# A change to a kernel

A Trainium2 kernel in raw Bass. Each change is traced through the code before it is run; then its result is given, and at the end why.

## The inputs

From the reference program:

~~~python
D_MODEL = 1024
BATCH = 1
SEQ = 256
DEPTH = 2
GRID_W = 64
CTX_LEN = 256
HEAD_DIM = 64
FOURIER_GROUPS = 4
FOURIER_GROUP_CH = 64
FOURIER_W = FOURIER_GROUPS * FOURIER_GROUP_CH
G_HEADS = 8
G_KV = 2
G_GROUP = G_HEADS // G_KV
W_HEADS = 4
W_KV = 2
W_GROUP = W_HEADS // W_KV
WINDOW = 128
Q_BLOCK = 128
N_BRANCH = 3
SPLIT_SIZES = (FOURIER_W,
               G_HEADS * HEAD_DIM, G_KV * HEAD_DIM, G_KV * HEAD_DIM,
               W_HEADS * HEAD_DIM, W_KV * HEAD_DIM, W_KV * HEAD_DIM,
               N_BRANCH * D_MODEL)
IN_W = sum(SPLIT_SIZES)
ROPE_THETA = 10000.0
N_EXPERTS = 16
CAPACITY_FACTOR = 2
EXPERT_FF = D_MODEL
EPS = 1e-6
NEG_INF = -1e30
DEPTH_2 = 1
CHUNK = 64
GLA_HEADS = 4
GLA_DK = 64
GLA_DV = 128
GLA_INNER = GLA_HEADS * GLA_DV
GLA_RANK = 16
GLA_GATE_NORM = 16.0
SSD_HEADS = 8
SSD_P = 64
SSD_N = 64
SSD_GROUPS = 2
SSD_INNER = SSD_HEADS * SSD_P
SSD_CONV_DIM = SSD_INNER + 2 * SSD_GROUPS * SSD_N
CONV_K = 3
D_MIX = GLA_INNER + SSD_INNER
def setup_inputs(seed=0):
    out = dict(first_inputs(seed))
    for name, value in second_inputs(seed + 1).items():
        if name != "x":
            out[name + "_2"] = value
    return out
def setup_inputs(seed=0):
    import zlib
    import numpy as np
    out = dict(_drawn_inputs(seed))
    spreads = {}
    factors = {'b_ada': 3.889,
     'norm1_g': 3.868,
     'q_norm_g': 8.0,
     'k_norm_g': 8.0,
     'sink': 8.0,
     'norm2_g': 2.735,
     'conv_b_2': 5.67,
     'gla_bg_f_2': 4.813,
     'gla_bg_b_2': 4.282,
     'd_skip_2': 4.48}
    for name, (base, spread) in spreads.items():
        noise = np.random.default_rng([zlib.crc32(name.encode()), seed]).standard_normal(out[name].shape)
        drawn = base * np.exp(spread * noise) if base else spread * noise
        out[name] = __import__('jax').numpy.asarray(drawn.astype(out[name].dtype))
    for name, factor in factors.items():
        out[name] = (out[name] * factor).astype(out[name].dtype)
    return out
~~~

## The kernel

This version passes the check below. Parts that the changes do not touch are left out, as marked.

~~~python
from contextlib import ExitStack
import numpy as np
import concourse.bass as bass
from concourse import mybir
F32 = mybir.dt.float32
ACT = mybir.ActivationFunctionType
ALU = mybir.AluOpType
AX = mybir.AxisListType.X
P = 128
D = 1024
KD = D // P
KH = KD // 2
SEQ = 256
TILES = 4
# ... lines 15 to 17 left out
HD = 64
EPS = 1e-6
# ... lines 20 to 28 left out
CONST = {}
def constants():
    parts, at = [], 0
    def put(name, a):
        nonlocal at
        a = np.asarray(a, np.float64).reshape(a.shape[0], -1)
        full = np.zeros((P, a.shape[1]))
# ... lines 36 to 42 left out
    norm = 1 / np.sqrt(SEQ * HD)
# ... lines 44 to 54 left out
    inv = np.float32(10000.0) ** (-np.arange(0, 32, 2, dtype=np.float32) / np.float32(32))
# ... lines 56 to 66 left out
        lev.append(((j >> l) == (i >> l)) & (((j // half) & 1) != ((i // half) & 1)))
# ... lines 68 to 74 stand in the diff
    last = {3: ((2, 2), None), 4: ((2, 3), None), 5: ((2, 4), (2, 3)), 6: ((2, 5), None), 7: (None, (2, 4))}
    return early, {0: first, 1: second, 2: last}
# ... lines 77 to 79 left out
    def step(self, name, k=1):
        self.n[name] = self.n.get(name, 0) + k
        return self.n[name]
class Slots:
    def __init__(self):
        self.turn, self.taken, self.holder = list(range(RING)), 0, {}
# ... lines 86 to 88 left out
        before = self.holder.get(r)
# ... lines 90 to 98 left out
def build(nc: bass.Bass, A, out):
    with ExitStack() as ctx:
# ... lines 101 to 109 left out
        S = Sems()
        X = sb("x_tokens", TILES, D)
        ring = sb("weight_ring", RING, SLOT)
        const = sb("const", sum(n for _, n in CONST.values()))
# ... lines 114 to 116 left out
        vec_in = sb("vec_in", 4, P)
        vecs = sb("vecs", 4, P)
        silu_pad = sb("silu_c", 78)
        silu_c = silu_pad[:, 0:48].rearrange("p (l k s) -> p l k s", l=3, k=KD)
        mod_cols = sb("mod_cols", 3 * 2, 2, KD, 2)
# ... lines 122 to 129 left out
        def bank_of(pool, n):
            return pool_banks[pool][(n - 1) % POOL]
# ... lines 132 to 146 left out
        zero = small[:, 0:1]
        flag, flag_a = small[:, 2:3], small[:, 3:4]
        ones = small[:, 1:2]
        ss, inv, rstd = small[:, 4:8], small[:, 8:12], small[:, 12:16]
        hT = area(0, KD, 512)
        xn = area(4096, TILES, D)
# ... lines 153 to 195 left out
        vec_loads = []
        for l in range(DEPTH):
            for at, ap in ((0, A["norm1_g"][l]), (8, A["norm2_g"][l]), (16, A["c"][0]), (24, A["c_ctx"]), (32, A["b_ada"][l])):
                n = ap.shape[0] // P
                vec_loads.append((vec_in[at:at + n, l, :], rows(ap)))
        for at, ap in ((0, A["norm_mix_pre_2"][0]), (8, A["norm_ffn_pre_2"][0]), (16, A["c_2"][0]), (24, A["c_ctx_2"]),
                       (32, A["b_mod_2"][0]), (80, A["conv_b_2"][0]), (86, A["gla_bg_f_2"][0]), (88, A["gla_bg_b_2"][0])):
            vec_loads.append((vec_in[at:at + ap.shape[0] // P, 2, :], rows(ap)))
        vec_loads.append((vec_in[0:54, 3, :], A["conv_w_2"][0].rearrange("y x (k p) -> (y x k) p", p=P)))
        VEC_ROWS = (80, 80, 90, 54)
        small_loads = ([], [])
        for l in range(DEPTH):
            small_loads[l].append((w_router[:, l, :, :], A["w_router"][l].rearrange("(p k) e -> p k e", p=P)))
            small_loads[l].append((qk_gain[:, l, 0, :], A["q_norm_g"][l].partition_broadcast(P)))
            small_loads[l].append((qk_gain[:, l, 1, :], A["k_norm_g"][l].partition_broadcast(P)))
# ... lines 211 to 217 stand in the diff
            low, high = b[:, 0:256], b[:, 256:512]
# ... lines 219 to 238 left out
        EARLY_STEPS, LATE_STEPS = mod_steps()
# ... lines 240 to 567 left out
                dve.tensor_tensor(X[:, t, :], xn[:, t, :], final_gain, ALU.mult).then_inc(S("dve_step"), 1)
# ... lines 569 to 575 left out
                dve.tensor_copy(x_raw[:, blk, :], b[:, :]).then_inc(S("freeD"), 1)
# ... lines 577 to 583 left out
                dve.tensor_scalar(xbc[:, blk, :], x_raw[:, blk, :], tap(1, 1), None, ALU.mult).then_inc(S("dve_step"), 1)
# ... lines 585 to 614 left out
            dve.tensor_scalar(dt_raw[0:16, :], b[0:16, :], dt_bias, None, ALU.add).then_inc(S("freeD"), 1)
# ... lines 616 to 620 left out
            dve.tensor_copy(lr_rows[0:32, :], b[0:32, :]).then_inc(S("freeD"), 1)
# ... lines 622 to 628 left out
                dve.tensor_scalar(qc[:, blk, :], b[:, 0:SEQ], SCALE, None, ALU.mult).then_inc(S("freeD"), 1)
# ... lines 630 to 633 left out
                dve.tensor_scalar(gates[:, n, :], b[:, :], vecs[:, 2, 86 + n:87 + n], None, ALU.add).then_inc(S("freeD"), 1)
# ... lines 635 to 641 left out
            dve.tensor_scalar(neg_a, neg_a, -1.0, None, ALU.mult).then_inc(S("dve_step"), 1)
            dve.wait_ge(S("dve_step"), due("dve_step"))
            dve.tensor_scalar(a_rows[0:16, :], dt_rows[0:16, :], neg_a, None, ALU.mult).then_inc(S("dve_step"), 1)
# ... lines 645 to 650 left out
                dve.tensor_tensor_scan(c[:, 1:257], a, a, 0.0, ALU.add, ALU.min).then_inc(S("dve_step"), 1)
                dve.wait_ge(S("dve_step"), due("dve_step"))
            lat, cx = cum_s[0:16, 0:257], cum_s[0:16, 257:514]
            dve.tensor_copy(decays[0:16, 0, :], lat[:, 1:257]).then_inc(S("dve_step"), 1)
            dve.wait_ge(S("dve_step"), due("dve_step"))
            dve.tensor_scalar(decays[0:16, 1, :], lat[:, 0:256], lat[:, 256:257], -1.0, ALU.subtract, ALU.mult).then_inc(S("dve_step"), 1)
            dve.wait_ge(S("dve_step"), due("dve_step"))
            dve.tensor_scalar(decays[0:16, 2, :], cx[:, 1:257], cx[:, 256:257], -1.0, ALU.subtract, ALU.mult).then_inc(S("dve_step"), 1)
            dve.wait_ge(S("dve_step"), due("dve_step"))
            dve.tensor_copy(decays[0:16, 3, :], cx[:, 0:256]).then_inc(S("dve_step"), 1)
# ... lines 661 to 664 left out
            dve.scalar_tensor_tensor(out=gates, in0=gates, scalar=0.0, in1=gate_tmp, op0=ALU.min, op1=ALU.subtract).then_inc(S("dve_step"), 1)
            dve.wait_ge(S("dve_step"), due("dve_step"))
            dve.tensor_scalar(gates, gates, 1.0 / 16.0, None, ALU.mult).then_inc(S("dve_step"), 1)
# ... lines 668 to 673 left out
                    dve.tensor_tensor_scan(cum_g[:, 2 * n + s, 1:257], g, g, 0.0, ALU.add, ALU.min).then_inc(S("dve_step"), 1)
# ... lines 675 to 678 left out
                dve.tensor_copy(QD[:, blk, :], f[:, 0, 1:257]).then_inc(S("dve_step"), 1)
                dve.wait_ge(S("dve_step"), due("dve_step"))
                dve.tensor_scalar(QD[:, 2 + blk, :], g[:, 0, 0:256], g[:, 0, 256:257], -1.0, ALU.subtract, ALU.mult).then_inc(S("dve_step"), 1)
                dve.wait_ge(S("dve_step"), due("dve_step"))
                dve.tensor_scalar(KD_rows[:, blk, :], f[:, 1, 1:257], f[:, 1, 256:257], -1.0, ALU.subtract, ALU.mult).then_inc(S("dve_step"), 1)
                dve.wait_ge(S("dve_step"), due("dve_step"))
                dve.tensor_copy(KD_rows[:, 2 + blk, :], g[:, 1, 0:256]).then_inc(S("dve_step"), 1)
# ... lines 686 to 690 left out
            dve.tensor_copy(V2[:, 2, :], b[:, :]).then_inc(S("freeD"), 1)
# ... lines 692 to 694 left out
                dve.tensor_tensor(decays[0:16, n, :], decays[0:16, n, :], dt_rows[0:16, SEQ:512], ALU.mult).then_inc(S("dve_step"), 1)
# ... lines 696 to 700 left out
                dve.tensor_tensor(QD[:, 2 * d:2 * d + 2, :], QD[:, 2 * d:2 * d + 2, :], qc, ALU.mult).then_inc(S("dve_step"), 1)
                dve.wait_ge(S("dve_step"), due("dve_step"))
                dve.tensor_tensor(KD_rows[:, 2 * d:2 * d + 2, :], KD_rows[:, 2 * d:2 * d + 2, :], kc[:, :, SEQ:512], ALU.mult).then_inc(S("dve_step"), 1)
# ... lines 704 to 714 left out
                dve.tensor_tensor(v[:, 0, :, :, 1, :], f1[:, :, :, 1, :], mf, ALU.subtract).then_inc(S("dve_step"), 1)
                dve.wait_ge(S("dve_step"), due("dve_step"))
                dve.tensor_tensor(v[:, 0, :, :, 0, :], mb, b0[:, :, :, 0, :], ALU.subtract).then_inc(S("dve_step"), 1)
                dve.wait_ge(S("dve_step"), due("dve_step"))
                dve.tensor_tensor(v[:, 1, :, :, 0, :], mf, f1[:, :, :, 0, :], ALU.subtract).then_inc(S("dve_step"), 1)
# ... lines 720 to 725 left out
                dve.tensor_tensor(v[:, 0], v[:, 0], qc, ALU.mult).then_inc(S("dve_step"), 1)
# ... lines 727 to 736 left out
                        dve.tensor_copy(att8[:, par, :], b[:, :]).then_inc(S("freeD"), 1)
# ... lines 738 to 743 left out
                    dve.tensor_tensor(dst.rearrange("p (n i) -> p n i", n=4), src, mask, ALU.mult).then_inc(S("freeD"), 1)
                    dve.wait_ge(S("freeD"), due("freeD"))
                    if l:
                        dve.tensor_tensor(att[:, par, :], att[:, par, :], lev_tmp, ALU.add).then_inc(S("dve_step"), 1)
# ... lines 748 to 751 left out
            dve.tensor_copy(cols, b[:, 0:224]).then_inc(S("freeD"), 1)
# ... lines 753 to 773 left out
                dve.tensor_tensor(bc_g[:, 0:4:3, :], tiles_[:, 0:4:3, :], C("after").unsqueeze(1).to_broadcast([P, 2, P]), ALU.mult).then_inc(S("dve_step"), 1)
# ... lines 775 to 778 left out
                dve.tensor_copy(bc_g[:, 1:3, :], tiles_[:, 1:3, :]).then_inc(S("freeD"), 1)
# ... lines 780 to 794 left out
            dve.tensor_copy(SS, b[:, :].rearrange("p (d n) -> p d n", d=2)).then_inc(S("freeD"), 1)
# ... lines 796 to 812 left out
                    dve.tensor_tensor(y, y, tmp, ALU.add).then_inc(S("dve_step"), 1)
# ... lines 814 to 818 left out
                dve.tensor_tensor(y, y, lev_tmp, ALU.add).then_inc(S("dve_step"), 1)
# ... lines 820 to 830 left out
                dve.tensor_scalar(iv[:, 0:n], sc[:, 0:n], 1.0 / width, EPS, ALU.mult, ALU.add).then_inc(S("dve_step"), 1)
# ... lines 832 to 840 left out
                dve.tensor_scalar(s[:, 0:256], b[:, 1:257], col(0, 16 + h), 0.0, ALU.subtract, ALU.min).then_inc(S("dve_step"), 1)
                dve.wait_ge(S("dve_step"), due("dve_step"))
                dve.tensor_scalar(s[:, 256:384], b[:, 129:257], col(1, 16 + h), 0.0, ALU.subtract, ALU.min).then_inc(S("freeD"), 1)
# ... lines 844 to 846 left out
                dve.tensor_scalar(s[:, 384:512], b[:, 0:128], col(0, 40 + h), 0.0, ALU.subtract, ALU.max).then_inc(S("dve_step"), 1)
# ... lines 848 to 1138 left out
        def _(pe):
            T = Tally()
            due = T.step
            def release(pool, units=1):
                for _ in range(units):
                    released.append(("full" + pool, T.n["free" + pool]))
# ... lines 1145 to 1150 left out
            def next_slot():
                return slots.take()[0]
            def turn(dst, src):
                return pe.transpose(dst, src, ident[0:src.shape[0], 0:src.shape[0]])
            def mod_step(cur, turned):
                if cur:
                    l, seg = cur
                    pe.wait_ge(S("freeD"), due("freeD"))
                    b = bank_of("D", T.n["freeD"])
                    r0 = next_slot()
                    pe.wait_ge(S(f"slot_landed{r0}"), due(f"slot_landed{r0}", 16))
                    r1 = next_slot()
                    pe.wait_ge(S(f"slot_landed{r1}"), due(f"slot_landed{r1}", 16))
                    for k in range(KH):
                        for half, r in ((0, r0), (1, r1)):
                            for n in range(2):
                                at = 64 * half + 32 * n
                                col = 2 * (KD * l + KH * half + k)
                                mm = pe.matmul(b[at:at + 32, :], silu_pad[:, col:col + 32], wide(r)[:, k, n * 512:n * 512 + 512],
                                               start=(k == 0), stop=(k == KH - 1))
                    mm.then_inc(S("fullD"), 1)
                    release("D", 2)
                if turned:
                    pe.wait_ge(S("seg_row_ready"), due("seg_row_ready"))
                    pe.wait_ge(S("freeD"), due("freeD"))
                    b = bank_of("D", T.n["freeD"])
                    for k in range(KD):
                        for n in range(2):
                            base = 64 * (turned[1] % 3)
                            q, pair = slice(base, base + 34), slice(base + 32 * n, base + 32 * n + 2)
                            if turned[0] < DEPTH and turned[1] > 2:
                                mm = pe.matmul(b[64 * n:64 * n + 64, 2 * k:2 * k + 2], row_tmp[q, k:512:KD], ident[q, pair], start=True, stop=True)
                            elif k // KH == n:
                                at = (k % KH) * P
                                mm = pe.matmul(b[:, 2 * k:2 * k + 2], row_tmp[q, at:at + P], ident[q, pair], start=True, stop=True)
                    mm.then_inc(S("fullD"), 1)
            def turn_streams(src, tiles, strided=False):
                for k in range(KD):
                    pool = "DA"[k % 2]
                    pe.wait_ge(S("free" + pool), due("free" + pool))
                    b = bank_of(pool, T.n["free" + pool])
                    for t in tiles:
                        mm = turn(b[:, t * P:t * P + P], src[:, t, every8(k) if strided else slice(k * P, k * P + P)])
                        if t == tiles[-1]:
                            mm.then_inc(S("full" + pool), 1)
            def dense(pool, t, r, lhs, c0=0, c1=512, ks=KD, signal=None):
                pe.wait_ge(S("free" + pool), due("free" + pool))
                b = bank_of(pool, T.n["free" + pool])
                for k in range(ks):
                    mm = pe.matmul(b[:, 0:c1 - c0], lhs[:, k, t * P:t * P + P], slot_view(r)[:, k, c0:c1],
                                   start=(k == 0), stop=(k == ks - 1))
                mm.then_inc(S("full" + pool), 1)
                return mm
            def broadcast_gate(l, g, streams):
                for s in range(streams):
                    for n in range(2):
                        q = 64 * g + 32 * n
                        rows_ = slice(q, q + 2)
                        pe.wait_ge(S("freeD"), due("freeD"))
# ... lines 1210 to 1231 stand in the diff
                    for c in range(2):
# ... lines 1233 to 1298 left out
            def bank(pool):
                pe.wait_ge(S("free" + pool), due("free" + pool))
                return bank_of(pool, T.n["free" + pool])
# ... lines 1302 to 1421 left out
            def experts(l):
# ... lines 1423 to 1515 left out
                    down(e)
# ... lines 1517 to 1535 stand in the diff
            pe_block2(pe, T, next_slot, release, turn, turn_streams, dense, broadcast_gate, mod_step)
        @block.sync
        def _(sp):
# ... lines 1539 to 1541 left out
            def load(*pieces):
                r, before = slots.take()
                if before is not None:
                    signal, jobs = released[before]
                    sp.wait_ge(S(signal), jobs)
                elif r == RING:
                    sp.wait_ge(S("fullD"), picks_turned[0])
                for dst, src in pieces:
                    sp.dma_start(dst(r), src).then_inc(S(f"slot_landed{r}"), 16)
# ... lines 1551 to 1558 left out
            for step in EARLY_STEPS:
                load_mod_step(*step)
            sp.wait_ge(S("gate_rows_clear"), 1)
            for l, L in enumerate(LAYERS):
                for g in range(2):
                    for n in range(2):
                        src = L["b_mod"][L["row"], (2 + 3 * g) * D + 512 * n:(2 + 3 * g) * D + 512 * n + 512]
                        q = 64 * g + 32 * n
                        sp.dma_start(gate_rows[q:q + 2, l, :], src.partition_broadcast(2)).then_inc(S("gate_bias_landed"), 16)
            for l in range(DEPTH):
# ... lines 1569 to 1574 stand in the diff
                for step in LATE_STEPS[l].values():
# ... lines 1576 to 1605 left out
        def _(dve):
            T = Tally()
            due = T.step
            def norm(dst, tiles):
                for t in tiles:
                    dve.tensor_tensor_reduce(dst[:, t, :], X[:, t, :], X[:, t, :], 1.0, 0.0, ALU.mult, ALU.add,
                                             ss[:, t:t + 1]).then_inc(S("dve_step"), 1)
                    dve.wait_ge(S("dve_step"), due("dve_step"))
                n = len(tiles)
                dve.tensor_scalar(inv[:, 0:n], ss[:, 0:n], 1.0 / D, EPS, ALU.mult, ALU.add).then_inc(S("dve_step"), 1)
                dve.wait_ge(S("dve_step"), due("dve_step"))
                dve.reciprocal(inv[:, 0:n], inv[:, 0:n]).then_inc(S("inv_ready"), 1)
                dve.wait_ge(S("inv_ready"), due("inv_ready"))
                dve.wait_ge(S("rstd_ready"), due("rstd_ready"))
                for t in tiles:
                    dve.tensor_scalar(dst[:, t, :], X[:, t, :], rstd[:, t:t + 1], None, ALU.mult).then_inc(S("xn_ready"), 1)
                    dve.wait_ge(S("xn_ready"), due("xn_ready"))
# ... lines 1623 to 1654 left out
            def modulate(dst, which, streams):
                for k in range(0, KD, 2):
                    dve.wait_ge(S("fullD"), due("fullD"))
                    b = bank_of("D", T.n["fullD"])
                    for s in range(streams):
                        signal = "freeD" if s == streams - 1 else "dve_step"
                        dve.tensor_scalar(dst[:, k, s * SEQ:s * SEQ + SEQ], b[:, s * SEQ:s * SEQ + SEQ],
                                          mod_cols[:, which, 0, k, s:s + 1], mod_cols[:, which, 1, k, s:s + 1],
                                          ALU.mult, ALU.add).then_inc(S(signal), 1)
                        dve.wait_ge(S(signal), due(signal))
                    dve.memset(flag, 0.0).then_inc(S("hT_ready_dve"), 1)
                    dve.wait_ge(S("hT_ready_dve"), due("hT_ready_dve"))
# ... lines 1667 to 1712 left out
            def attention(l, streams):
# ... lines 1714 to 1739 left out
                for step, (s, t, grp) in enumerate(groups):
# ... lines 1741 to 1745 left out
                    dve.reciprocal(row_inv, row_sum[step % 2]).then_inc(S("dve_step"), 1)
# ... lines 1747 to 1750 left out
                    if step - 1 in LATE_STEPS[l]:
                        mod_step(*LATE_STEPS[l][step - 1])
                    if step + 2 < len(groups):
                        take_scores(step + 2, *groups[step + 2])
                if len(groups) - 1 in LATE_STEPS[l]:
                    mod_step(*LATE_STEPS[l][len(groups) - 1])
# ... lines 1757 to 1767 stand in the diff
                            for n, (d, s) in enumerate(z_pieces(t, u, b)):
                                signal = "freeD" if n else "dve_step"
                                dve.tensor_copy(d, s).then_inc(S(signal), 1)
                                dve.wait_ge(S(signal), due(signal))
                        elif u:
                            dve.wait_ge(S("fullD"), due("fullD"))
                            b = bank_of("D", T.n["fullD"])
                            dve.tensor_copy(Z[:, t, u * 512 + 256:u * 512 + 512], b[:, 0:256]).then_inc(S("freeD"), 1)
                            dve.wait_ge(S("freeD"), due("freeD"))
                def take_fourier():
                    for c in range(2):
                        dve.wait_ge(S("fullD"), due("fullD"))
                        b = bank_of("D", T.n["fullD"])
                        dve.tensor_copy(four[:, c, :], b[:, :]).then_inc(S("freeD"), 1)
# ... lines 1782 to 1788 stand in the diff
                dve.wait_ge(S("z1_ready_act"), due("z1_ready_act"))
                heads_norm(l, own)
                for t in range(2):
                    rope(t, GQ, 10)
                take_z(2)
# ... lines 1794 to 1797 left out
                dve.memset(flag, 0.0).then_inc(S("rope_ready"), 1)
# ... lines 1799 to 1806 left out
                for n in range(2):
                    for br in range(3):
                        for t in own:
# ... lines 1810 to 1812 left out
                            dst = m_sum[:, t, n * 512:n * 512 + 512]
# ... lines 1814 to 1845 left out
                if l == 0:
# ... lines 1847 to 1854 left out
                    take_places(0)
# ... lines 1856 to 1861 stand in the diff
                dve.tensor_scalar(inv[:, t:t + 1], ss[:, t:t + 1], 1.0 / D, EPS, ALU.mult, ALU.add).then_inc(S("dve_step"), 1)
                dve.wait_ge(S("dve_step"), due("dve_step"))
                dve.reciprocal(inv[:, t:t + 1], inv[:, t:t + 1]).then_inc(S("inv_ready"), 1)
                dve.wait_ge(S("inv_ready"), due("inv_ready"))
                dve.wait_ge(S("rstd_ready"), due("rstd_ready"))
                dve.tensor_scalar(xn2[:, t, :], X[:, t, :], rstd[:, t:t + 1], None, ALU.mult).then_inc(S("xn_ready"), 1)
                dve.wait_ge(S("xn_ready"), due("xn_ready"))
            def modulate_tokens(l, s):
                for i in (0, 2):
                    dve.wait_ge(S("fullD"), due("fullD"))
                    b = bank_of("D", T.n["fullD"])
                    for j in range(2):
                        k = 2 * i + 2 * j
                        signal = "freeD" if j else "dve_step"
                        dve.tensor_scalar(h2T[s][:, k, :], b[:, j * SEQ:j * SEQ + SEQ], mod_cols[:, 2 * l + 1, 0, k, s:s + 1],
                                          mod_cols[:, 2 * l + 1, 1, k, s:s + 1], ALU.mult, ALU.add).then_inc(S(signal), 1)
# ... lines 1878 to 1948 left out
            def experts(l):
# ... lines 1950 to 1958 left out
                for k in range(0, KD, 2):
                    dve.wait_ge(S("fullD"), due("fullD"))
                    b = bank_of("D", T.n["fullD"])
                    dve.tensor_scalar(xgT[:, k, :, CAP * last:CAP * last + CAP], b[:, :].rearrange("p (e c) -> p e c", c=CAP),
                                      mod_cols[:, 2 * l + 1, 0, k, last:last + 1], mod_cols[:, 2 * l + 1, 1, k, last:last + 1], ALU.mult, ALU.add).then_inc(S("freeD"), 1)
                    dve.wait_ge(S("freeD"), due("freeD"))
                dve.wait_ge(S("xgT_done"), due("xgT_done"))
                dve.memset(flag, 0.0).then_inc(S("xg_ready"), 1)
                dve.wait_ge(S("xg_ready"), due("xg_ready"))
                for t in (2 * last, 2 * last + 1):
                    dve.wait_ge(S("fullD"), due("fullD"))
                    b = bank_of("D", T.n["fullD"])
# ... lines 1971 to 1977 stand in the diff
                            dve.wait_ge(S("fullD"), due("fullD"))
# ... lines 1979 to 1984 stand in the diff
                        dve.wait_ge(S("fullD"), due("fullD"))
# ... lines 1986 to 1988 left out
                        dve.memset(flag, 0.0).then_inc(S("freeD"), 1)
                        dve.wait_ge(S("freeD"), due("freeD"))
                take_hidden()
                for e in range(E):
# ... lines 1993 to 1996 left out
                    dve.memset(flag, 0.0).then_inc(S("freeD"), 1)
# ... lines 1998 to 2000 left out
                    if e % 4 == 0 and e:
                        take_scatter()
# ... lines 2003 to 2005 left out
                    for n in range(2):
                        for s in range(ns):
# ... lines 2008 to 2011 left out
                                              gate2_b[rows_, s, n * 512:n * 512 + 512], ALU.mult).then_inc(S(signal), 1)
# ... lines 2013 to 2019 stand in the diff
            dve.wait_ge(S("router_pad_clear"), due("router_pad_clear"))
            for _ in range(POOL):
                dve.memset(flag, 0.0).then_inc(S("freeD"), 1)
# ... lines 2023 to 2026 left out
# ... lines 2027 to 2046 stand in the diff
# ... lines 2047 to 2049 left out
            dve_block2(dve, T, norm, modulate, add_gated, mod_step)
        @block.scalar
        def _(act):
            T = Tally()
            due = T.step
            def norm(n):
                act.wait_ge(S("inv_ready"), due("inv_ready"))
                act.activation(rstd[:, 0:n], inv[:, 0:n], ACT.Sqrt).then_inc(S("rstd_ready"), 1)
                act.wait_ge(S("rstd_ready"), due("rstd_ready"))
            def heads_norm():
                act.wait_ge(S("inv_ready"), due("inv_ready"))
                act.activation(head_rstd, head_inv, ACT.Sqrt).then_inc(S("rstd_ready"), 1)
                act.wait_ge(S("rstd_ready"), due("rstd_ready"))
            def modulate(dst, which, streams):
                for k in range(1, KD, 2):
                    act.wait_ge(S("fullA"), due("fullA"))
                    b = bank_of("A", T.n["fullA"])
                    for s in range(streams):
                        signal = "freeA" if s == streams - 1 else "act_step"
                        act.activation(dst[:, k, s * SEQ:s * SEQ + SEQ], b[:, s * SEQ:s * SEQ + SEQ], ACT.Identity,
                                       scale=mod_cols[:, which, 0, k, s:s + 1], bias=mod_cols[:, which, 1, k, s:s + 1]).then_inc(S(signal), 1)
                        act.wait_ge(S(signal), due(signal))
                    act.activation(flag_a, zero, ACT.Copy).then_inc(S("hT_ready_act"), 1)
                    act.wait_ge(S("hT_ready_act"), due("hT_ready_act"))
            def attention(l, streams):
                groups = [(t // 2, t, grp) for t in range(2 * streams) for grp in range(3)]
                def exponentiate(step, s, t, grp):
# ... lines 2077 to 2079 left out
                    for h in range(4):
                        signal = "exp_ready" if h == 3 and grp < 2 else "act_step"
                        act.activation(probs[:, h, 0:nk], probs[:, h, 0:nk], ACT.Exp, bias=neg[:, h:h + 1],
                                       accum_out=row_sum[step % 2][:, h:h + 1]).then_inc(S(signal), 1)
# ... lines 2084 to 2109 left out
            def take_q(t):
                for j, pairs in ((0, 4), (4, 2)):
# ... lines 2112 to 2114 left out
                                   ACT.Copy).then_inc(S("freeA"), 1)
# ... lines 2116 to 2125 stand in the diff
                            act.wait_ge(S("fullA"), due("fullA"))
                            b = bank_of("A", T.n["fullA"])
                            for n, (d, s) in enumerate(z_pieces(t, u, b)):
                                signal = "freeA" if n else "act_step"
                                act.activation(d, s, ACT.Copy).then_inc(S(signal), 1)
                                act.wait_ge(S(signal), due(signal))
                        elif u:
                            act.wait_ge(S("fullA"), due("fullA"))
                            b = bank_of("A", T.n["fullA"])
                            act.activation(Z[:, t, u * 512 + 256:u * 512 + 512], b[:, 0:256], ACT.Copy).then_inc(S("freeA"), 1)
                            act.wait_ge(S("freeA"), due("freeA"))
                take_z(0)
                act.activation(flag_a, zero, ACT.Copy).then_inc(S("fourier_in_act"), 1)
# ... lines 2139 to 2163 left out
                for n in range(2):
                    for br in range(3):
                        for t in own:
# ... lines 2167 to 2172 left out
                            act.activation(flag_a, zero, ACT.Copy).then_inc(S("sig_ready"), 1)
                            act.wait_ge(S("sig_ready"), due("sig_ready"))
                act.wait_ge(S("sig_used"), due("sig_used", len(own)))
                for k in range(1, KD, 2):
                    act.wait_ge(S("fullA"), due("fullA"))
                    b = bank_of("A", T.n["fullA"])
                    act.activation(mT[:, k, 0:P * len(own)], b[:, 0:P * len(own)], ACT.Copy).then_inc(S("freeA"), 1)
# ... lines 2180 to 2185 stand in the diff
                act.wait_ge(S("rstd_ready"), due("rstd_ready"))
            def modulate_tokens(l, s):
                for i in (1, 3):
                    act.wait_ge(S("fullA"), due("fullA"))
                    b = bank_of("A", T.n["fullA"])
                    for j in range(2):
                        k = 4 * (i // 2) + 1 + 2 * j
                        signal = "freeA" if j else "act_step"
                        act.activation(h2T[s][:, k, :], b[:, j * SEQ:j * SEQ + SEQ], ACT.Identity,
                                       scale=mod_cols[:, 2 * l + 1, 0, k, s:s + 1], bias=mod_cols[:, 2 * l + 1, 1, k, s:s + 1]).then_inc(S(signal), 1)
                        act.wait_ge(S(signal), due(signal))
                    act.activation(flag_a, zero, ACT.Copy).then_inc(S("hT_ready_act"), 1)
                    act.wait_ge(S("hT_ready_act"), due("hT_ready_act"))
# ... lines 2199 to 2209 left out
            def experts(l):
# ... lines 2211 to 2239 left out
                act.activation(flag_a, zero, ACT.Copy).then_inc(S("xgT_done"), 1)
                act.wait_ge(S("xgT_done"), due("xgT_done"))
                R = CAP * ns
                for e in range(E):
                    for n in range(2):
                        job = gate_up_jobs[l, e] + n
# ... lines 2246 to 2265 stand in the diff
                mixer(l)
                experts(l)
            act_block2(act, T, norm, modulate)
# ... lines 2269 to 2286 left out
~~~

## The check

Each version is built for the chip and then run in the instruction-level simulator with its race detector on. The run must end, and the outputs must be finite and agree with the reference within bounds. A version can fail by a data race, a semaphore race, a deadlock, NaN or inf, wrong values, a read of memory that it has not written, or a refusal by the build. The simulator fills memory that was never written with NaN and refuses most reads of bytes that still belong to an earlier tile.

## Change 1, to the kernel above

~~~diff
--- before.py
+++ after.py
@@ -68,7 +68,7 @@
     put("levels", np.stack(lev, 1))
     return np.concatenate(parts, 1).astype(np.float32)
 def mod_steps():
-    early = [((0, 0), None), ((0, 1), (0, 0)), (None, (0, 1))]
+    early = [((0, 0), None), (None, (0, 0)), ((0, 1), None), (None, (0, 1))]
     first = {1: ((0, 2), None), 3: ((0, 3), None), 5: ((0, 4), (0, 3)), 7: ((0, 5), (0, 4)),
              8: ((1, 0), None), 10: ((1, 1), (1, 0)), 11: (None, (1, 1))}
     second = {0: ((1, 2), None), 1: ((1, 3), None), 2: ((1, 4), (1, 3)), 3: ((1, 5), (1, 4)), 4: ((2, 0), None), 5: ((2, 1), (2, 0))}
@@ -211,7 +211,7 @@
             small_loads[l].append((sinks[:, l, :], A["sink"][l].partition_broadcast(P)))
             for n, ap in enumerate((A["norm2_g"][l], A["b_ada"][l][3 * D:4 * D], A["b_ada"][l][4 * D:5 * D])):
                 small_loads[l].append((vec_rows[:, l, n, :], ap.rearrange("(p k) -> p k", p=P)))
-        N_VEC, N_SMALL = len(vec_loads), len(small_loads[0])
+        N_VEC, N_VEC0, N_SMALL = len(vec_loads), 5, len(small_loads[0])
         def z_pieces(t, u, b):
             q = Z[:, t, GQ:GK].rearrange("p (j o d) -> p o j d", o=2, d=HD)
             w = Z[:, t, WQ:WK].rearrange("p (j o d) -> p o j d", o=2, d=HD)
@@ -1210,22 +1210,49 @@
                         b = bank_of("D", T.n["freeD"])
                         pe.matmul(b[:, :], ident[rows_, q + s:q + s + 1].to_broadcast([2, P]), gate_rows[rows_, l, :],
                                   start=True, stop=True).then_inc(S("fullD"), 1)
+            def turn_half(s, pool):
+                if pool == "A":
+                    pe.wait_ge(S("xn_ready"), due("xn_ready", 2))
+                for i in range(2):
+                    b = bank(pool)
+                    for j in range(2):
+                        for t in range(2):
+                            at, k = (2 * j + t) * P, 4 * i + 2 * j + (pool == "A")
+                            mm = turn(b[:, at:at + P], xn[:, 2 * s + t, k * P:k * P + P])
+                    mm.then_inc(S("full" + pool), 1)
+            def wait_stream():
+                pe.wait_ge(S("hT_ready_dve"), due("hT_ready_dve", 2))
+                pe.wait_ge(S("hT_ready_act"), due("hT_ready_act", 2))
             def mixer(l):
                 tiles = range(TILES)
                 own = range(TILES) if l == 0 else range(2)
-                pe.wait_ge(S("xn_ready"), due("xn_ready", TILES))
-                turn_streams(xn, range(TILES))
-                pe.wait_ge(S("hT_ready_dve"), due("hT_ready_dve", 4 * 1))
-                pe.wait_ge(S("hT_ready_act"), due("hT_ready_act", 4 * 1))
-                for u in range(3):
-                    r = next_slot()
-                    pe.wait_ge(S(f"slot_landed{r}"), due(f"slot_landed{r}", 16))
+                weights = [next_slot(), next_slot(), next_slot()]
+                def in_proj(u, t):
+                    lone = t not in own
+                    dense("DA"[t % 2], t, weights[u], hT, 256 if lone else 0, 512)
+                if l:
+                    turn_half(0, "A")
+                turn_half(0, "D")
+                wait_stream()
+                pe.wait_ge(S(f"slot_landed{weights[0]}"), due(f"slot_landed{weights[0]}", 16))
+                in_proj(0, 0)
+                if l:
+                    turn_half(1, "A")
+                turn_half(1, "D")
+                for t in own[1:]:
+                    if t == 2:
+                        wait_stream()
+                    in_proj(0, t)
+                release("A")
+                if l:
+                    wait_stream()
+                for u in (1, 2):
+                    pe.wait_ge(S(f"slot_landed{weights[u]}"), due(f"slot_landed{weights[u]}", 16))
                     for t in tiles:
-                        lone = t not in own
-                        if lone and u == 0:
-                            continue
-                        dense("DA"[t % 2], t, r, hT, 256 if lone else 0, 512)
+                        in_proj(u, t)
                     release("A")
+                if l == 0:
+                    pe.wait_ge(S("const_landed"), 16)
                 pe.wait_ge(S("fourier_in_dve"), due("fourier_in_dve"))
                 pe.wait_ge(S("fourier_in_act"), due("fourier_in_act"))
                 for s in range(len(own) // 2):
@@ -1517,19 +1544,25 @@
                 pe.wait_ge(S("out_ready"), due("out_ready", 4))
                 scatter(3)
                 slots.drop(RING)
-            pe.wait_ge(S("const_landed"), 16)
-            pe.wait_ge(S("vecs_landed"), due("vecs_landed", 16 * N_VEC))
+            pe.wait_ge(S("ident_landed"), 16)
+            pe.wait_ge(S("vecs0_landed"), 16 * N_VEC0)
             pe.wait_ge(S("small_ready"), due("small_ready"))
-            pe.wait_ge(S("freeD"), due("freeD"))
-            b = bank_of("D", T.n["freeD"])
-            for v in range(4):
+            b = bank("D")
+            turn(b[:, 0:VEC_ROWS[0]], vec_in[0:VEC_ROWS[0], 0, :]).then_inc(S("fullD"), 1)
+            pe.wait_ge(S("silu_c_ready"), due("silu_c_ready", 2))
+            mod_step(*EARLY_STEPS[0])
+            pe.wait_ge(S("vecs_landed"), 16 * (N_VEC - N_VEC0))
+            b = bank("D")
+            for v in range(1, 4):
                 mm = turn(b[:, v * P:v * P + VEC_ROWS[v]], vec_in[0:VEC_ROWS[v], v, :])
-                if v == 3:
-                    mm.then_inc(S("fullD"), 1)
-            pe.wait_ge(S("silu_c_ready"), due("silu_c_ready", 6))
+            mm.then_inc(S("fullD"), 1)
+            mod_step(*EARLY_STEPS[1])
+            turn_half(0, "A")
+            turn_half(1, "A")
+            pe.wait_ge(S("silu_c_ready"), due("silu_c_ready", 4))
+            for step in EARLY_STEPS[2:]:
+                mod_step(*step)
             pe.wait_ge(S("router_pad_clear"), 1)
-            for step in EARLY_STEPS:
-                mod_step(*step)
             for l in range(DEPTH):
                 mixer(l)
                 experts(l)
@@ -1569,6 +1602,8 @@
                 w = A["w_in"][l]
                 for u in range(3):
                     load_cols(w, 512 * u, 512 * u + 512)
+                    if l == 0 and u == 1:
+                        sp.dma_start(const[:, P:], A["const"][:, P:]).then_inc(S("const_landed"), 16)
                 if l == 0:
                     for dst, src in small_loads[1]:
                         sp.dma_start(dst, src).then_inc(S("smalls_landed_1"), 16)
@@ -1757,11 +1792,8 @@
                 dve.wait_ge(S("fullA"), probs_turned_jobs[l, len(groups) - 1])
             def mixer(l):
                 own = range(TILES) if l == 0 else range(2)
-                if l:
-                    norm(xn, range(TILES))
-                modulate(hT, 2 * l, 2)
-                def take_z(u):
-                    for t in range(0, TILES, 2):
+                def take_z(u, tiles=(0, 2)):
+                    for t in tiles:
                         if t in own:
                             dve.wait_ge(S("fullD"), due("fullD"))
                             b = bank_of("D", T.n["fullD"])
@@ -1782,7 +1814,17 @@
                         dve.wait_ge(S("freeD"), due("freeD"))
                         dve.memset(flag, 0.0).then_inc(S("four_ready"), 1)
                         dve.wait_ge(S("four_ready"), due("four_ready"))
-                take_z(0)
+                modulate_stream(l, 0)
+                if l:
+                    start_tile(2)
+                    start_tile(3)
+                    finish_tile(2)
+                    finish_tile(3)
+                take_z(0, (0,))
+                modulate_stream(l, 1)
+                take_z(0, (2,))
+                if l == 0:
+                    dve.wait_ge(S("const_landed"), 16)
                 dve.memset(flag, 0.0).then_inc(S("fourier_in_dve"), 1)
                 dve.wait_ge(S("fourier_in_dve"), due("fourier_in_dve"))
                 take_z(1)
@@ -1856,6 +1898,28 @@
                     add_out(3, 1)
                     norm_tile(3)
                     weigh_picks(0)
+            def start_tile(t):
+                dve.wait_ge(S("squares_ready"), due("squares_ready"))
+                dve.tensor_scalar(inv[:, t:t + 1], ss[:, t:t + 1], 1.0 / D, EPS, ALU.mult, ALU.add).then_inc(S("dve_step"), 1)
+                dve.wait_ge(S("dve_step"), due("dve_step"))
+                dve.reciprocal(inv[:, t:t + 1], inv[:, t:t + 1]).then_inc(S("inv_ready"), 1)
+                dve.wait_ge(S("inv_ready"), due("inv_ready"))
+            def finish_tile(t):
+                dve.wait_ge(S("rstd_ready"), due("rstd_ready"))
+                dve.tensor_scalar(xn[:, t, :], X[:, t, :], rstd[:, t:t + 1], None, ALU.mult).then_inc(S("xn_ready"), 1)
+                dve.wait_ge(S("xn_ready"), due("xn_ready"))
+            def modulate_stream(l, s):
+                for i in range(2):
+                    dve.wait_ge(S("fullD"), due("fullD"))
+                    b = bank_of("D", T.n["fullD"])
+                    for j in range(2):
+                        k = 4 * i + 2 * j
+                        signal = "freeD" if j else "dve_step"
+                        dve.tensor_scalar(hT[:, k, s * SEQ:s * SEQ + SEQ], b[:, j * SEQ:j * SEQ + SEQ], mod_cols[:, 2 * l, 0, k, s:s + 1],
+                                          mod_cols[:, 2 * l, 1, k, s:s + 1], ALU.mult, ALU.add).then_inc(S(signal), 1)
+                        dve.wait_ge(S(signal), due(signal))
+                    dve.memset(flag, 0.0).then_inc(S("hT_ready_dve"), 1)
+                    dve.wait_ge(S("hT_ready_dve"), due("hT_ready_dve"))
             def norm_tile(t):
                 dve.tensor_tensor_reduce(xn2[:, t, :], X[:, t, :], X[:, t, :], 1.0, 0.0, ALU.mult, ALU.add, ss[:, t:t + 1]).then_inc(S("dve_step"), 1)
                 dve.wait_ge(S("dve_step"), due("dve_step"))
@@ -1971,7 +2035,7 @@
                     dve.tensor_copy(putT[:, t, :, :], b[:, :].rearrange("p (g i) -> p g i", g=4)).then_inc(S("freeD"), 1)
                     dve.wait_ge(S("freeD"), due("freeD"))
                 R = CAP * ns
-                def take_scatter():
+                def take_scatter(final=False):
                     for t in range(nt):
                         for n in range(2):
                             x = X[:, t, n * 512:n * 512 + 512]
@@ -1979,6 +2043,11 @@
                             b = bank_of("D", T.n["fullD"])
                             dve.tensor_tensor(x, b[:, :], x, ALU.add).then_inc(S("freeD"), 1)
                             dve.wait_ge(S("freeD"), due("freeD"))
+                            if final and n:
+                                dve.memset(flag, 0.0).then_inc(S("x_ready"), 1)
+                                dve.wait_ge(S("x_ready"), due("x_ready"))
+                            if final and t > 1:
+                                (start_tile, finish_tile)[n](t - 2)
                 def take_hidden():
                     for n in range(2):
                         dve.wait_ge(S("silu_ready"), due("silu_ready"))
@@ -2013,7 +2082,7 @@
                             dve.wait_ge(S(signal), due(signal))
                     dve.memset(flag, 0.0).then_inc(S("out_ready"), 1)
                     dve.wait_ge(S("out_ready"), due("out_ready"))
-                take_scatter()
+                take_scatter(l == 0)
             dve.memset(small[:, :], 0.0).then_inc(S("dve_step"), 1)
             dve.wait_ge(S("dve_step"), due("dve_step"))
             dve.memset(w_router_pad[:, 2 * KD * E:], 0.0).then_inc(S("router_pad_clear"), 1)
@@ -2027,20 +2096,28 @@
             dve.wait_ge(S("small_ready"), due("small_ready"))
             dve.memset(silu_pad[:, :], 0.0).then_inc(S("small_ready_a"), 1)
             dve.wait_ge(S("small_ready_a"), due("small_ready_a"))
-            dve.wait_ge(S("const_landed"), 16)
             dve.wait_ge(S("fullD"), due("fullD"))
             b = bank_of("D", T.n["fullD"])
-            for v in range(4):
-                dve.tensor_copy(vecs[:, v, 0:VEC_ROWS[v]], b[:, v * P:v * P + VEC_ROWS[v]]).then_inc(S("dve_step"), 1)
-                dve.wait_ge(S("dve_step"), due("dve_step"))
+            dve.tensor_copy(vecs[:, 0, 0:VEC_ROWS[0]], b[:, 0:VEC_ROWS[0]]).then_inc(S("freeD"), 1)
+            dve.wait_ge(S("freeD"), due("freeD"))
+            dve.memset(flag, 0.0).then_inc(S("vecs0_ready"), 1)
+            dve.wait_ge(S("vecs0_ready"), due("vecs0_ready"))
+            for t in range(0, TILES, 2):
+                dve.wait_ge(S("ctx_landed" if t else "x_landed"), 16)
+                start_tile(t)
+                start_tile(t + 1)
+                finish_tile(t)
+                finish_tile(t + 1)
+            mod_step(*EARLY_STEPS[0])
+            dve.wait_ge(S("fullD"), due("fullD"))
+            b = bank_of("D", T.n["fullD"])
+            for v in range(1, 4):
+                signal = "freeD" if v == 3 else "dve_step"
+                dve.tensor_copy(vecs[:, v, 0:VEC_ROWS[v]], b[:, v * P:v * P + VEC_ROWS[v]]).then_inc(S(signal), 1)
+                dve.wait_ge(S(signal), due(signal))
             dve.memset(flag, 0.0).then_inc(S("vecs_ready"), 1)
             dve.wait_ge(S("vecs_ready"), due("vecs_ready"))
-            dve.wait_ge(S("x_landed"), 16)
-            dve.wait_ge(S("ctx_landed"), 16)
-            dve.memset(flag, 0.0).then_inc(S("freeD"), 1)
-            dve.wait_ge(S("freeD"), due("freeD"))
-            norm(xn, range(TILES))
-            for step in EARLY_STEPS:
+            for step in EARLY_STEPS[1:]:
                 mod_step(*step)
             dve.memset(flag, 0.0).then_inc(S("mod_cols_ready"), 1)
             dve.wait_ge(S("mod_cols_ready"), due("mod_cols_ready"))
@@ -2116,10 +2193,13 @@
                     act.wait_ge(S("freeA"), due("freeA"))
             def mixer(l):
                 own = range(TILES) if l == 0 else range(2)
-                norm(TILES)
                 if l == 0:
                     act.wait_ge(S("mod_cols_ready"), due("mod_cols_ready"))
-                modulate(hT, 2 * l, 2)
+                modulate_stream(l, 0)
+                if l:
+                    root_tile(2)
+                    root_tile(3)
+                modulate_stream(l, 1)
                 def take_z(u):
                     for t in range(1, TILES, 2):
                         if t in own:
@@ -2180,6 +2260,21 @@
                     act.wait_ge(S("freeA"), due("freeA"))
                     act.activation(flag_a, zero, ACT.Copy).then_inc(S("mT_ready_act"), 1)
                     act.wait_ge(S("mT_ready_act"), due("mT_ready_act"))
+            def modulate_stream(l, s):
+                for i in range(2):
+                    act.wait_ge(S("fullA"), due("fullA"))
+                    b = bank_of("A", T.n["fullA"])
+                    for j in range(2):
+                        k = 4 * i + 2 * j + 1
+                        signal = "freeA" if j else "act_step"
+                        act.activation(hT[:, k, s * SEQ:s * SEQ + SEQ], b[:, j * SEQ:j * SEQ + SEQ], ACT.Identity,
+                                       scale=mod_cols[:, 2 * l, 0, k, s:s + 1], bias=mod_cols[:, 2 * l, 1, k, s:s + 1]).then_inc(S(signal), 1)
+                        act.wait_ge(S(signal), due(signal))
+                    act.activation(flag_a, zero, ACT.Copy).then_inc(S("hT_ready_act"), 1)
+                    act.wait_ge(S("hT_ready_act"), due("hT_ready_act"))
+            def square_tile(t):
+                act.activation(xn[:, t, :], X[:, t, :], ACT.Square, accum_out=ss[:, t:t + 1]).then_inc(S("squares_ready"), 1)
+                act.wait_ge(S("squares_ready"), due("squares_ready"))
             def root_tile(t):
                 act.wait_ge(S("inv_ready"), due("inv_ready"))
                 act.activation(rstd[:, t:t + 1], inv[:, t:t + 1], ACT.Sqrt).then_inc(S("rstd_ready"), 1)
@@ -2246,20 +2341,44 @@
                         act.wait_ge(S("fullD"), job)
                         act.activation(silu_g[0:R, n, :], bank_of("D", job)[0:R, :], ACT.Silu).then_inc(S("silu_ready"), 1)
                         act.wait_ge(S("silu_ready"), due("silu_ready"))
-            act.dma_start(const[:, :], A["const"]).then_inc(S("const_landed"), 16)
+                if l == 0:
+                    act.activation(flag_a, zero, ACT.Sqrt).then_inc(S("act_step"), 1)
+                    act.wait_ge(S("act_step"), due("act_step"))
+                    for t in range(TILES):
+                        act.wait_ge(S("x_ready"), due("x_ready"))
+                        square_tile(t)
+                        if t in (1, 2):
+                            root_tile(t - 1)
+            act.dma_start(const[:, 0:P], A["const"][:, 0:P]).then_inc(S("ident_landed"), 16)
+            for dst, src in vec_loads[:N_VEC0]:
+                act.dma_start(dst, src).then_inc(S("vecs0_landed"), 16)
             act.dma_start(X[:, 0:2, :], A["x"][0].rearrange("(t p) n -> p t n", p=P)).then_inc(S("x_landed"), 16)
             act.dma_start(X[:, 2:4, :], A["ctx"][0].rearrange("(t p) n -> p t n", p=P)).then_inc(S("ctx_landed"), 16)
-            for dst, src in vec_loads:
+            for dst, src in vec_loads[N_VEC0:]:
                 act.dma_start(dst, src).then_inc(S("vecs_landed"), 16)
             act.wait_ge(S("small_ready_a"), due("small_ready_a"))
             for _ in range(POOL):
                 act.activation(flag_a, zero, ACT.Copy).then_inc(S("freeA"), 1)
                 act.wait_ge(S("freeA"), due("freeA"))
-            act.wait_ge(S("vecs_ready"), due("vecs_ready"))
-            for l in range(3):
+            def silu_conditions(l):
                 for s in range(2):
                     act.activation(silu_c[:, l, :, s], vecs[:, l, 16 + 8 * s:24 + 8 * s], ACT.Silu).then_inc(S("silu_c_ready"), 1)
                     act.wait_ge(S("silu_c_ready"), due("silu_c_ready"))
+            act.wait_ge(S("vecs0_ready"), due("vecs0_ready"))
+            silu_conditions(0)
+            act.wait_ge(S("x_landed"), 16)
+            square_tile(0)
+            square_tile(1)
+            root_tile(0)
+            root_tile(1)
+            act.wait_ge(S("ctx_landed"), 16)
+            square_tile(2)
+            square_tile(3)
+            root_tile(2)
+            root_tile(3)
+            act.wait_ge(S("vecs_ready"), due("vecs_ready"))
+            silu_conditions(1)
+            silu_conditions(2)
             for dst, src in small_loads[0]:
                 act.dma_start(dst, src).then_inc(S("smalls_landed_0"), 16)
             for l in range(DEPTH):
~~~

### Trace

1. The diff in order.
   - `mod_steps`: the early list grows from 3 to 4 entries, one action each.
   - `N_VEC0 = 5` splits the vector loads.
   - PE: `turn_half` and `wait_stream` are added. `mixer` takes three slots at its start and mixes transposes with projections (`xn`, `hT`, pools D and A, `hT_ready_*`). It also gains a wait on `const_landed`.
   - PE start: `ident_landed`, `vecs0_landed`, a split of `vecs_landed`, and `silu_c_ready` waited as 2 then 4 more.
   - SP: `const[:, P:]` is loaded after w_in piece 1.
   - DVE: `take_z(u, tiles)`, `modulate_stream`, `start_tile`, `finish_tile`; the final scatter signals `x_ready` and normalizes tiles 0 and 1; the start is reordered.
   - ACT: `square_tile`, `modulate_stream`, squares at the end of `experts(0)`, a reordered start and split loads.

2. Early steps. Does any step read a row before it exists? PE runs `((0,0),None)`, `(None,(0,0))`, `((0,1),None)`, `(None,(0,1))`. Each turned part waits `pe.wait_ge(S("seg_row_ready"), due("seg_row_ready"))`, values 1 and 2, and DVE walks the same list. Weight slots are still taken in the order (0,0), (0,1), two each. Entries with no `cur` were already in the old list. Closed.

3. Silu padding. `silu_pad[:, col:col + 32]` at l=0 has `col` from 0 to 14, so step (0,0) reads columns 0 to 45, while layer 0 owns only 0:16. Columns 16:48 are later written by `silu_conditions(1)` and `(2)`. Can those writes race with the matmul? ACT does them after `vecs_ready`. DVE raises that after copying rows 1..3, which waits for the `fullD` that PE raises after the (0,0) matmuls. The Trainium skill's TensorE page says matmuls complete in program order, so the reads are over. The earlier zeroing is ordered too: ACT waits `small_ready_a` before its first freeA, and PE waits for 2 of `silu_c_ready`. Step (0,1) follows a wait for 6. Closed, and `(None,(0,0))` reads no silu column.

4. Start order on pool D. PE: vector 0, row (0,0), vectors 1..3, turn (0,0), row (0,1), turn (0,1). DVE: copy `vecs[:, 0]`, four tile norms, `mod_step(*EARLY_STEPS[0])`, vectors 1..3, `EARLY_STEPS[1:]`. The orders agree, one freeD per job. During the norms DVE needs only ACT, which needs `vecs0_ready`, `x_landed` and `ctx_landed`. No cycle.

5. Norm handshake at the start. ACT: square 0, square 1, root 0, root 1, then tiles 2 and 3. DVE: start 0, start 1, finish 0, finish 1, then the next pair. `squares_ready` reaches 1, 2; `inv_ready` 1, 2; `rstd_ready` 1, 2. Each wait takes the next value of its tally. `square_tile` writes `xn[:, t]` and `finish_tile` overwrites it after squares, inverse and root. Ordered.

6. Does pool A hold four early banks? `turn_half(0,"A")` and `turn_half(1,"A")` take four banks, and ACT frees none before `mod_cols_ready`, which needs PE's later steps. With `POOL` of 3 this would hang. The value of `POOL` is left out. The PSUM page gives eight banks, and the pools named are D and A, so four each is consistent. No printed line shows a smaller pool.

7. DMA waits. `vecs0_landed` is waited at 16·5 and `vecs_landed` at 16·(N_VEC−5), each the full sum, as the DMA page requires for shared semaphores. The first five `vec_loads` are layer 0's, filling rows 0..79, and `VEC_ROWS[0]` is 80. PE reads `ident` after `ident_landed`. Its place in columns 0:P rests on lines left out.

8. The rest of `const`. Who reads it before it lands? Removing the early wait moves it: DVE waits 16 after `take_z(0, (2,))` and PE before the Fourier matmuls. Of `const`, the printed work before that uses `ident` only. SP issues the load after w_in 1. By then SP has loaded two mod steps, whose slots PE releases without needing const. No deadlock.

9. Mixer l=0. D order on PE: stream 0 twice, projection 0, stream 1 twice, projection 2. DVE: `modulate_stream(0,0)`, `take_z(0,(0,))`, `modulate_stream(0,1)`, `take_z(0,(2,))`. Equal. A order: four early transposes, projections 1 and 3; ACT: two streams, then `take_z(0)`. Equal. Index check: `at=(2*j+t)*P` places k=4i+2j at `j*SEQ`, the columns read; odd k goes to A, and ACT uses `4*i+2*j+1`. `wait_stream` counts 2 before tile 0 and 4 before tile 2. Stream 1's writes to `hT` and the reads of tiles 0 and 1 are disjoint columns.

10. Weight slots. Taking three numbers early keeps SP's order. The u=0 release follows t=3, a pool A job, at l=0, or t=1, also A, at l=1. So `fullA` covers the last reader, and the earlier D projection is complete because matmuls finish in order.

11. End of `experts(0)`. DVE at t=2: n=0 adds, then `start_tile(0)`; n=1 adds, raises `x_ready` 3, then `finish_tile(0)`. At t=3, the same for tile 1. ACT: x 1, square 0; x 2, square 1, root 0; x 3, square 2, root 1; x 4, square 3. Root 0 needs inverse 0, raised at t=2, n=0, and `finish_tile(0)` needs only root 0. Root 1 needs `start_tile(1)` at t=3, n=0, which precedes x 4. No cycle; X tile t is complete before its square.

12. Mixer l=1. PE: A half 0, D half 0, projection 0, A half 1 waiting for two more `xn_ready`, D half 1, projection 1. DVE: modulate stream 0, start 2, start 3, finish 2, finish 3, take projection 0, modulate stream 1. ACT: stream 0, root 2, root 3, stream 1. Everything meets. `take_z(0,(2,))` does nothing there, since tile 2 is not in `own` and u is 0. ACT reads `mod_cols` for l=1 after `x_ready`, later than DVE's late mod steps.

13. Aliasing. `xn = area(4096, TILES, D)`. Squares and `finish_tile` now write it while the last scatter runs, and Z tile 0 is written while `xn` tiles 2 and 3 are still needed. Do `putT`, expert outputs or `Z` share 4096..8191? Their placements are left out, so no finding rests on them.

14. Legality. ACT Square with `accum_out` on SBUF uses a form already present in `exponentiate`. `ACT.Sqrt` into `flag_a` reads `zero`. New transposes write 128-column pieces of one bank as before. `router_pad_clear` moves later on PE, but DVE waits for it before granting the first freeD, so the order holds.

15. Weighing: counts, bank orders and handshakes all meet. The riskiest printed access is the 32-column silu read of step 3, closed by `vecs_ready` following the later `fullD`. What remains open is only the hidden layout and `POOL`. The forecast is a pass.

Verdict before the run: it passes the check (chance of passing: 70 in 100).

### Result

The version passed the check.

## Why change 1 passed

A near version failed with a data race:

~~~text
RaceCondition: Single-core race (core 0)
READ(silu_c) without proper synchronization with prior op WRITE(silu_c) which is Activation instruction #37, but this READ is only synchronized with Activation instructions through #36.
Prior Instruction I-10666 : ACT Activation wait:S[vecs_ready]>=1 out=[dt.float32@silu_c_set+16:[[78, 128], [2, 8]]] in=[dt.float32@vecs_set+144:[[512, 128], [1, 8]], 0, 1, 0] func=ActivationFunctionType.Silu  update:S[silu_c_ready]++1
[cut]
~~~

From that version to this one:

~~~diff
--- before.py
+++ after.py
@@ -1560,7 +1560,7 @@
             turn_half(0, "A")
             turn_half(1, "A")
+            pe.wait_ge(S("silu_c_ready"), due("silu_c_ready", 4))
             for step in EARLY_STEPS[2:]:
                 mod_step(*step)
-            pe.wait_ge(S("silu_c_ready"), due("silu_c_ready", 4))
             pe.wait_ge(S("router_pad_clear"), 1)
             for l in range(DEPTH):
~~~

The delicate place is the padded condition read. `silu_pad[:, col:col + 32]` at layer 0 has `col` from 0 to 14, so it covers columns 0 to 45, while layer 0 owns only 0 to 15. `silu_conditions(1)` and `(2)` write columns 16 to 47.

Step (0,0) reads early: ACT writes those columns only after `vecs_ready`, which DVE raises after the `fullD` that follows those matmuls. Step (0,1) comes after that point, and `pe.wait_ge(S("silu_c_ready"), due("silu_c_ready", 4))` ahead of `EARLY_STEPS[2:]` brings its wait to 6.

The near version puts that wait after the loop. Its message names a Silu with `wait:S[vecs_ready]>=1`, output `silu_c_set+16` and input `vecs_set+144`, which is layer 1, s=0. The reader is not named, but between the two places of the wait only the (0,1) matmuls read `silu_c`. ACT is known only through #36, likely `root_tile(3)`, which PE inherits through `xn_ready`.

The rule comes from code and message: a read spanning columns another engine writes must be ordered against each of those writes, before or after it, even if its own layer's columns are ready. Whether the race would alter the used output rows is not run.

On a chip. No chip run of this version is shown, and a pass in the simulator leaves that open.

The trace in hindsight. The forecast was right, and step 3 decided it: it counted columns 0 to 45, separated step (0,0) from (0,1), and closed the latter with "Step (0,1) follows a wait for 6". The near run confirms that this wait is needed. The last step names only the `vecs_ready` ordering, which protects (0,0); the later read rests on the wait for 6.

Steps 6, 7 and 13 rested on left-out lines: the value of `POOL`, the place of `ident`, and the areas beside `xn`. The pass settles that, in the simulator, none of them causes a hang or a detected fault.

To carry over. When start-up work is split so that a padded matmul runs earlier, compare every column its slice reads, padding included, with the writers still to come. Check that a wait or a completion chain orders each such write against each such read.
